# A change to a kernel

A Trainium2 kernel in raw Bass. Each change is traced through the code before it is run; then its result is given, and at the end why.

## The inputs

From the reference program:

~~~python
D_MODEL = 1024
BATCH = 1
SEQ = 1024
DEPTH = 1
HEAD_DIM = 64
NSA_HEADS = 4
NSA_KV_HEADS = 1
NSA_GROUP = NSA_HEADS // NSA_KV_HEADS
CMP_BLOCK = 32
CMP_STRIDE = 16
SEL_BLOCK = 32
SEL_TOPK = 4
WINDOW = 512
FORCE_SCORE = 1.0e4
S5_WIDTH = 256
S5_GROUP = 16
S5_GROUPS = S5_WIDTH // S5_GROUP
S5_STATE = 64
SB_HEADS = 4
D_FF = 2048
CONV_WIDTH = 3
Q_BLOCK = 128
NORM_EPS = 1e-6
NEG_INF = -1e30
N_BRANCHES = 3
NSA_Q = NSA_HEADS * HEAD_DIM
NSA_KV = NSA_KV_HEADS * HEAD_DIM
SB_WIDTH = SB_HEADS * HEAD_DIM
OFF_NSA_Q = 0
OFF_CMP = OFF_NSA_Q + NSA_Q
OFF_SEL = OFF_CMP + 2 * NSA_KV
OFF_WIN = OFF_SEL + 2 * NSA_KV
OFF_NSA_G = OFF_WIN + 2 * NSA_KV
OFF_S5 = OFF_NSA_G + NSA_HEADS * 3
OFF_SB = OFF_S5 + S5_WIDTH
OFF_MG = OFF_SB + 3 * SB_WIDTH
IN_COLS = OFF_MG + N_BRANCHES * D_MODEL
kernel_name = 'hybrid_nsa_s5_stickbreak_convffn'
~~~

The reference program's inputs, by name, type and shape:

~~~text
x: float32 [1, 1024, 1024]
norm_mix: float32 [1, 1024]
w_in: float32 [1, 1024, 4748]
nsa_q_gain: float32 [1, 64]
nsa_k_gain: float32 [1, 3, 64]
cmp_pe: float32 [1, 32, 64]
cmp_wk: float32 [1, 1, 32, 64, 64]
cmp_wv: float32 [1, 1, 32, 64, 64]
s5_a_re: float32 [1, 16, 64]
s5_a_im: float32 [1, 16, 64]
s5_log_dt: float32 [1, 16]
s5_b_re: float32 [1, 16, 64, 16]
s5_b_im: float32 [1, 16, 64, 16]
s5_c_re: float32 [1, 16, 16, 64]
s5_c_im: float32 [1, 16, 16, 64]
s5_d: float32 [1, 16, 16]
s5_w_glu: float32 [1, 256, 256]
w_br_nsa: float32 [1, 256, 1024]
w_br_s5: float32 [1, 256, 1024]
w_br_sb: float32 [1, 256, 1024]
w_out: float32 [1, 1024, 1024]
norm_ffn: float32 [1, 1024]
w_up: float32 [1, 1024, 4096]
conv_w: float32 [1, 3, 4096]
conv_b: float32 [1, 4096]
w_down: float32 [1, 2048, 1024]
~~~

## The kernel

This version passes the check below. Parts that the changes do not touch are left out, as marked.

~~~python
from contextlib import ExitStack
import concourse.bass as bass
from concourse import mybir
F32 = mybir.dt.float32
F32R = mybir.dt.float32r
BF16 = mybir.dt.bfloat16
I32 = mybir.dt.int32
ALU = mybir.AluOpType
ACT = mybir.ActivationFunctionType
AX = mybir.AxisListType
P = 128
D = 1024
L = 1024
KC = D // P
TB = L // P
HALF = 512
HD = 64
NH = 4
N_CMP = (L - 32) // 16 + 1
# ... lines 20 to 23 left out
EPS = 1e-6
NEG = -1e30
# ... lines 26 to 36 left out
PANELS = [("col", OFF_S5), ("col", OFF_S5 + P)]
# ... lines 38 to 47 left out
P_NSAMERGE = len(PANELS)
# ... lines 49 to 57 left out
def merge_panel(q):
    if q < 8:
        return P_S5MERGE + q if q < 4 else P_NSAPROJ + 5 + q - 4
    return (P_SBMERGE if q < 16 else P_NSAMERGE) + q % 8
def program(nc, x, norm_mix, w_in, nsa_q_gain, nsa_k_gain, cmp_pe, cmp_wk, cmp_wv,
# ... lines 63 to 65 left out
    with ctx:
        def sb(name, shape, dt=F32, at=ctx):
            return at.enter_context(nc.sbuf_tensor(name, shape, dt))
        def sem(name):
            return ctx.enter_context(nc.semaphore(name))
        ps = ctx.enter_context(nc.psum_tensor("ps", [P, 8, HALF], F32))
        hTh = sb("hTh", [P, KC, L], F32R)
        plain = ExitStack()
# ... lines 74 to 78 left out
        wl = sb("wl", [P, 2, SLOT], F32R)
        zero1 = sb("zero1", [P, 1])
        ident = sb("ident", [P, P])
# ... lines 82 to 88 stand in the diff
        sel_a = sb("sel_a", [P, TB, N_SEL], BF16)
        gain1 = sb("gain1", [P, KC])
        gain2 = sb("gain2", [P, KC])
        minus_gain2 = sb("minus_gain2", [P, KC])
        qgain = sb("qgain", [P, HD])
        kgain = sb("kgain", [P, 3, HD])
        peT = sb("peT", [P, 32])
        convw = sb("convw", [P, 3, 32])
        convb = sb("convb", [P, 32])
        rowss = sb("rowss", [P, 3, TB])
# ... lines 99 to 110 stand in the diff
        branch = ExitStack()
        br_h = sb("br_h", [P, 2, L], F32R, at=branch)
# ... lines 113 to 118 stand in the diff
        conv = sb("conv", [P, 2, 2, L], at=ffn)
        plain = ExitStack()
        hxh32 = sb("hxh32", [P, 12, HALF], at=plain)
        plain.close()
        hxh = sb("hxh", [P, 12, HALF], F32R, at=ffn)
        plain = ExitStack()
# ... lines 125 to 137 left out
        xn = [arena1[:, 1024 * i:1024 * (i + 1)] for i in range(6)]
# ... lines 139 to 184 left out
        STEPS = []
# ... lines 186 to 202 left out
        SB_FILLS = [(q, k) for q in range(4) for k in (range(10) if q == 0 else (0, 1, 2, 3, 8, 4, 5, 6, 7, 9))]
        def sb_fills(j):
# ... lines 205 to 208 left out
            rest = SB_FILLS[8:]
            n, w, i = len(rest), NJ - FILL0 - 8, j - FILL0 - 8
            return rest[n * i // w:n * (i + 1) // w]
        qT = arena1[:, 0:4096].rearrange("p (n h q) -> p n h q", n=TB, h=NH)
        kselT = arena1[:, 4096:5120]
        kwinT = arena1[:, 5120:6144]
# ... lines 215 to 220 stand in the diff
        kcmpT, vcmp = a3(3072, 64), a3(3136, 64)
        NB = NH * N_CMP
        pcmp = arena2[:, 0:4 * NB].rearrange("p (n h c) -> p n h c", n=4, h=NH)
# ... lines 224 to 247 left out
        def S(name):
            if name not in sems:
                sems[name] = sem(name)
            return sems[name]
# ... lines 252 to 266 left out
        for kind, arg in PANELS:
            n += n_prod(kind, arg)
            prod_after.append(n)
        def prod_before(p):
            return prod_after[p - 1] if p else 0
        landed, per_slot = [], [0, 0]
        for p, (kind, arg) in enumerate(PANELS):
# ... lines 274 to 279 stand in the diff
        def blocks(br, n):
            return list(range(max(0, n - 4), n + 1)) if br == "win" else list(range(n + 1))
        ROWS, PIECES = [], []
        for n in range(TB):
            for br in ("win", "sel"):
# ... lines 285 to 289 left out
        NPC = len(PIECES)
# ... lines 291 to 298 left out
        FILLS = 100
        fills = [("fill", k) for k in range(FILLS)]
# ... lines 301 to 308 left out
        F = lambda a, b=None: fills[a:a + 1 if b is None else b]
        PLAN = [("cmp", 0)] + F(0) + [("cmp", 1)] + F(1) + [("cmp", 2)] + F(2) + [("cmp", 3)] + F(3)
        PLAN += [("q", n) for n in range(4)] + F(4) + [("q", 4), ("q", 5)] + F(5) + [("q", 6), ("q", 7)] + F(6)
        PLAN += [("kt", 0)] + F(7, 10) + [("cs", 0)] + F(10) + [("cs", 1)] + F(11) + [("cs", 2)] + F(12) + [("cs", 3)]
        PLAN += F(13) + [("half", 0), ("soft", 0)] + F(14, 22) + [("split", 0)] + F(22, 37)
# ... lines 314 to 321 stand in the diff
                PLAN.append(("scale", ROW_END[i - LAG_SCALE]))
            if 0 <= i - LAG_T < NPC:
# ... lines 324 to 329 stand in the diff
                PLAN.append(("pv", i - LAG_PV))
            if i - LAG_OUT in N_END:
                PLAN.append(("o", N_END[i - LAG_OUT]))
# ... lines 333 to 338 stand in the diff
            return g if g < 8 else 4 + g % 4
        UP_LEFT = ["a11", "a12", "s1", "n2", "s4", "s3", "a22"]
        DN_LEFT = ["a12", "a11", "s1", "n2", "s4", "s3", "a22"]
# ... lines 342 to 390 left out
        for n, piece in enumerate(LOADS):
# ... lines 392 to 402 left out
        def landed_block(eng, piece):
            eng.wait_ge(S(f"landed{RAW_SLOT[piece]}"), RAW_COUNT[piece])
# ... lines 405 to 436 left out
        def _(eng):
            def load_x(tiles):
                for t in tiles:
                    eng.dma_start(merged[:, t, :], x[0, t * P:(t + 1) * P, :]).then_inc(S(f"landed{t}"), 16)
# ... lines 441 to 481 left out
            for p, (kind, arg) in enumerate(PANELS):
# ... lines 483 to 531 left out
                    eng.wait_ge(S("s5_y_ps"), 4)
                    load(wglu.rearrange("p (k n) -> p k n", k=2), s5_w_glu[0].rearrange("(k p) n -> p k n", p=P), "wglu_in")
                if p == P_NSAPROJ + 2:
# ... lines 535 to 540 stand in the diff
                    load_v(0)
                    load_v(1)
                if p - 2 in V_AFTER:
# ... lines 544 to 551 left out
            def load_block(piece):
                j, name = piece
                if piece in RAW_AFTER:
                    eng.wait_ge(S("fw_split"), RAW_AFTER[piece])
                if j == "dn":
                    kind, *at = DN_RIGHT[name // 8]
                    rows = slice(name % 8 * P, (name % 8 + 1) * P)
# ... lines 559 to 568 left out
                eng.dma_start(dst, src).then_inc(S(f"landed{RAW_SLOT[piece]}"), 16)
# ... lines 570 to 581 left out
            for hf in range(2):
                eng.dma_start(x2_dram[hf * HALF:(hf + 1) * HALF, :].rearrange("(t p) d -> p t d", p=P),
                              merged[:, 4 * hf:4 * hf + 4, :]).then_inc(S("x2_saved"), 16)
# ... lines 585 to 613 left out
        def _(eng):
            seq = [0]
            def then(ins):
                seq[0] += 1
                ins.then_inc(S("pool_seq"), 1)
                eng.wait_ge(S("pool_seq"), seq[0])
            def select(out_, pattern, op, fill, base, mult):
                then(eng.affine_select(out=out_, in_=out_, pattern=pattern, compare_op=op, fill=fill,
                                       base=base, channel_multiplier=mult))
# ... lines 623 to 630 left out
            def split(p, n, s_in, v_in, s_hi, s_lo):
# ... lines 632 to 636 left out
                eng.tensor_tensor(wl[:, p, 0:n], raw[:, p, 0:n], wh[:, p, 0:n].bitcast(F32),
                                  ALU.subtract).then_inc(s_lo, 1)
# ... lines 639 to 645 left out
            split_panel(0)
            split_panel(1)
            then(eng.memset(strict_mask[:, :], 0.0))
# ... lines 649 to 656 stand in the diff
            select(cmp_ok[:, :], [[-16, N_CMP]], ALU.is_ge, 0.0, -31, 1)
            then(eng.memset(sel_m[:, :, :], 1.0))
            select(sel_m[:, :, :], [[P, TB], [-32, N_SEL]], ALU.is_ge, 0.0, -32, 1)
            then(eng.memset(sel_m[:, :, 0:1], 0.0))
            then(eng.memset(sel_a[:, :, :], 0.0))
            select(sel_a[:, :, :], [[P, TB], [-32, N_SEL]], ALU.is_ge, FORCE, -32, 1)
# ... lines 663 to 674 stand in the diff
                          allow_small_or_imprecise_dtypes=True))
            then(eng.iota(kwinT[64:65, :], pattern=[[1, L]], base=0, channel_multiplier=0,
                          allow_small_or_imprecise_dtypes=True))
            then(eng.memset(kselT[96:P, :], 1.0))
            select(kselT[96:P, :], [[1, L]], ALU.is_ge, 0.0, 0, -32)
# ... lines 680 to 691 left out
            eng.memset(zero1[:, :], 0.0).then_inc(S("nsa_consts"), 1)
            eng.wait_ge(S("nsa_consts"), 1)
# ... lines 694 to 747 left out
        def _(eng):
            mm = eng.matmul
# ... lines 750 to 753 left out
            def norm_transposes(tag, hf, groups=range(KC)):
                eng.wait_ge(S("ident_ready"), 1)
                for c in groups:
                    g = hf * KC + c
                    if tag == "n2" and 8 <= g < 12:
                        eng.wait_ge(S("x2_part"), TB + g - 3)
                    elif tag == "n2" and g >= 4:
                        eng.wait_ge(S("n2lo"), 2 * g - 14 if g >= 8 else g - 3)
                    elif g >= 8:
                        eng.wait_ge(S(tag + "lo"), g - 3)
                    elif tag == "n2":
# ... lines 765 to 771 stand in the diff
            def panel_ready(p):
                eng.wait_ge(S("w_split"), p + 1)
            def col_half(p, hf, bank, part=None, low=None):
                s = p % 2
                for kc in range(KC) if part is None else (2 * part, 2 * part + 1):
# ... lines 777 to 803 left out
            def merge_piece(q, piece):
# ... lines 805 to 807 left out
                if piece < 2:
                    panel_ready(p)
                    eng.wait_ge(S("th_done"), 2 * (q - 1) + piece + 1)
                    if q == 16 and piece == 0:
                        eng.wait_ge(S("th_done"), 32)
                    if q == 16 and piece == 1:
                        eng.wait_ge(S("pT_read"), NPC)
# ... lines 815 to 818 left out
            def branch_half(q, hf):
# ... lines 820 to 829 left out
                elif q == 16:
                    eng.wait_ge(S("br_read"), 32)
                    eng.wait_ge(S("on_read"), TB)
# ... lines 833 to 846 left out
                ins.then_inc(S("cT_ps"), 1)
            def tile_transposes(hf, groups):
# ... lines 849 to 855 stand in the diff
                            eng.wait_ge(S("n1lo"), g - 3)
                        ins = eng.transpose(ps[:, n_bank(g), k * P:(k + 1) * P],
                                            xn[t % 6][:, c * P:(c + 1) * P], ident[:, :])
# ... lines 859 to 879 left out
            def lag_kernels():
                eng.wait_ge(S("e_ready"), 1)
                eng.wait_ge(S("main_free"), 9)
                for i in range(8):
                    for ri in range(2):
                        ins = mm(ps[:, 0, 32 * i:32 * i + 32], e_pow[ri][:, i, :, :].rearrange("p m c -> p (m c)"),
                                 cT[ri][:, 32 * i:32 * i + 32], start=i == 0 and ri == 0, stop=ri == 1,
                                 skip_group_check=True)
# ... lines 888 to 921 left out
            def s5_lags():
                eng.wait_ge(S("toep_in"), 16 * S5_CHUNK)
                eng.wait_ge(S("v_read"), 2)
                for b in range(4):
                    for k in range(4):
                        g = 2 * (b // 2 * 4 + k) + b % 2
                        mm(ps[:, 4 + b, k * P:(k + 1) * P], u_grp[:, g, :], toep[:, g, :], start=k == 0, stop=False,
                           skip_group_check=True)
# ... lines 930 to 973 left out
            def sb_z(j):
                g, h2, n, kb, nb, first = STEPS[2 * j]
                diag = kb + nb == n + 1
# ... lines 977 to 985 left out
                if diag:
                    for e in range(2):
                        ins = mm(ps[:, e, HALF - P:HALF], ident16[:, :], strict_mask[:, :], start=False, stop=True,
                                 skip_group_check=True)
# ... lines 990 to 999 left out
            def sb_pv(j):
                g, h2, n, kb, nb, first = STEPS[2 * j]
# ... lines 1002 to 1120 left out
            def x_free(i):
                if i < 2:
                    eng.wait_ge(S("cs_read"), 2)
                elif i - 2 in (4, 9):
                    eng.wait_ge(S("mk_read"), 1 + (i - 2) // 9)
# ... lines 1126 to 1129 left out
            for op in PLAN:
# ... lines 1131 to 1133 left out
                elif kind == "cmp":
# ... lines 1135 to 1138 left out
                    for l in range(8 * n, 8 * n + 8):
                        for b in range(2):
                            r = slice(64 * b, 64 * b + 64)
                            ins = mm(ps[0:N_CMP, 2 + b, 0:HD], cmp_in[r, l, :], cmp_w[r, l, :], start=l == 0, stop=l == 31,
                                     skip_group_check=True)
                            if l == 31:
                                ins.then_inc(S("cmp_done"), 1)
                elif kind == "kt":
                    eng.wait_ge(S("kcmp_normed"), 1)
                    eng.transpose(ps[0:HD, 2, 0:N_CMP], kcn, ident[0:N_CMP, 0:N_CMP]).then_inc(S("kcmpT_ps"), 1)
# ... lines 1149 to 1155 left out
                elif kind == "cs":
                    if n == 0:
                        eng.wait_ge(S("nsa_consts"), 1)
# ... lines 1159 to 1186 left out
                elif kind == "mk":
# ... lines 1188 to 1190 left out
                    for m in range(4):
                        ins = mm(ps[96:P, 4 + i % 2, m * P:(m + 1) * P], mbias[:, m, :], ident[:, :],
                                 start=True, stop=True, skip_group_check=True)
                    ins.then_inc(S("mk_fill"), 1)
# ... lines 1195 to 1201 stand in the diff
                        eng.wait_ge(S("pcT_read"), 8)
                        eng.wait_ge(S("cs_read"), 4)
# ... lines 1204 to 1211 stand in the diff
                    if diag:
                        ins = mm(ps[:, bank, w - P:w], ident16[:, :], diag_mask[:, :], start=False, stop=True,
                                 skip_group_check=True)
                    ins.then_inc(S("sc_fill"), 1)
                elif kind == "tp":
                    row, kb, nb, off = PIECES[n]
                    eng.wait_ge(S("p_scaled"), row + 1)
# ... lines 1219 to 1226 left out
                elif kind == "pv":
                    row, kb, nb, off = PIECES[n]
                    m, br, h = ROWS[row][:3]
                    eng.wait_ge(S("pT_read"), n + 1)
                    if br == "win" and h == 1 and off == 0:
                        if m >= 2:
                            eng.wait_ge(S("on_read"), m - 1)
                        else:
                            eng.wait_ge(S("cmp_out"), TB)
                            eng.wait_ge(S("cs_read"), 4)
# ... lines 1237 to 1247 left out
            def out_tiles(g, i, tiles):
                p = P_OUT + 4 * g + i
                panel_ready(p)
                for tb in tiles:
                    if i == 0:
# ... lines 1253 to 1258 left out
                        else:
                            eng.wait_ge(S("p_exp"), NPC)
                            eng.wait_ge(S("on_read"), TB)
# ... lines 1262 to 1280 left out
            def up_product(j, i):
                n = AT[j, i]
                eng.wait_ge(S("fw_split"), W_COUNT["low", n])
                bank = up_bank(j, ("c21", "c11", "c12", "c21", "c12", "c21", "c21")[i])
# ... lines 1285 to 1346 left out
        def _(eng):
            seq = [0]
            def then(ins):
                seq[0] += 1
                ins.then_inc(S("act_seq"), 1)
                eng.wait_ge(S("act_seq"), seq[0])
            def norm_tiles(tag, source_ready, t0, t1):
                for tb in range(t0, t1 + 1):
                    if tb < t1:
                        source_ready(tb)
# ... lines 1357 to 1367 stand in the diff
                    eng.wait_ge(S(tag + "ps"), g + 1)
                    eng.activation(hTh[:, c, hf * HALF:(hf + 1) * HALF], ps[:, n_bank(g, tag), :], ACT.Copy,
                                   scale=gain[:, c:c + 1]).then_inc(S(tag + "hi"), 1)
            def panel_high(p):
# ... lines 1372 to 1375 left out
                eng.activation(wh[:, p % 2, 0:n], raw[:, p % 2, 0:n], ACT.Copy).then_inc(S("w_hi"), 1)
# ... lines 1377 to 1379 left out
            norm_tiles("n1", x_ready, 0, 4)
# ... lines 1381 to 1383 left out
            norm_tiles("n1", x_ready, 4, TB)
            norm_high("n1", gain1, 1)
            def evac(m):
# ... lines 1387 to 1394 left out
                eng.activation(dst, ps[:, m % 4, :], ACT.Copy, scale=SCALE if 4 <= m < 8 else 1.0).then_inc(S("main_free"), 1)
# ... lines 1396 to 1426 left out
            eng.activation(g_lag, ps[:, 0, 0:256], ACT.Copy).then_inc(S("lag_read"), 1)
            for b in range(4):
                eng.wait_ge(S("wst_ps"), b + 1)
                eng.activation(w_in_st[:, b // 2, b % 2 * 4:b % 2 * 4 + 4, :].rearrange("p i n -> p (i n)"),
                               ps[:, 4 + b, :], ACT.Copy).then_inc(S("wst_read"), 1)
# ... lines 1432 to 1437 left out
            def merge_gate(q, hf):
# ... lines 1439 to 1443 left out
                elif q > 8:
                    eng.wait_ge(S("merge_done"), 2 * (q - 9) + hf + 1)
# ... lines 1446 to 1463 left out
            for j in range(NJ + 2):
# ... lines 1465 to 1477 left out
                if j in (S5_GLU + 1, S5_GLU + 3):
                    for hf in range(2):
# ... lines 1480 to 1495 stand in the diff
                    merge_gate(fill_piece(n)[0], fill_piece(n)[1] // 4)
                elif kind == "q" and n % 2:
# ... lines 1498 to 1501 left out
                elif kind == "split":
                    eng.wait_ge(S("prod"), prod_after[merge_panel(7)])
                    eng.wait_ge(S("o_read"), 4)
                    for k in range(2):
                        eng.activation(br_h[:, k, :], mixT[:, k, :], ACT.Copy).then_inc(S("mix_hi"), 1)
# ... lines 1507 to 1512 left out
                elif kind == "pc":
                    eng.wait_ge(S("pc_fill"), n + 1)
                    if n >= 2:
                        eng.wait_ge(S("pvc_done"), n - 1)
# ... lines 1517 to 1522 stand in the diff
                    if end >= 4:
                        eng.wait_ge(S("pT_ps"), end - 3)
                    else:
                        eng.wait_ge(S("pvc_done"), TB)
                        eng.wait_ge(S("mk_fill"), 2)
                    for i in range(NPC):
                        row, kb, nb, off = PIECES[i]
# ... lines 1530 to 1534 left out
                elif kind == "tp":
# ... lines 1536 to 1542 left out
                    eng.activation(pT_slot(n % 4, nb), src, ACT.Copy).then_inc(S("pT_read"), 1)
            def mixed_high(j):
                eng.wait_ge(S("merge_done"), 16 + 2 * j + 2)
                dst = first_h[:, j, :] if j < 3 else hTh[:, j, :]
                eng.activation(dst, merged[:, j, :], ACT.Copy, scale=0.5).then_inc(S("mT_hi"), 1)
# ... lines 1548 to 1555 left out
            def weight_high(n):
# ... lines 1557 to 1567 left out
                eng.activation(whf[:, w_slot(n)], raw_piece(n), ACT.Copy).then_inc(S("fw_hi"), 1)
# ... lines 1569 to 1583 left out
            def copy_x(j, i):
# ... lines 1585 to 1588 left out
                eng.activation(x_copy[:, :], ps[:, up_bank(j, "c21"), :], ACT.Copy).then_inc(S("up_copied"), 1)
# ... lines 1590 to 1593 left out
            def dn_high(f):
# ... lines 1595 to 1610 left out
                eng.activation(high, src, ACT.Copy).then_inc(S("dn_hi_x"), 1)
# ... lines 1612 to 1618 left out
            x2_ready = lambda tb: eng.wait_ge(S("x2_part"), TB + tb + 1)
            norm_tiles("n2", x2_ready, 0, 4)
# ... lines 1621 to 1623 left out
            norm_tiles("n2", x2_ready, 4, 6)
            norm_high("n2", gain2, 0, range(4, KC))
            norm_tiles("n2", x2_ready, 6, TB)
# ... lines 1627 to 1634 left out
            for c in range(4):
                eng.wait_ge(S("n2lo"), 21 + c)
                eng.activation(hxh[:, 4 + c, :], hx32[:, 4 + c, :], ACT.Copy).then_inc(S("n2hi"), 1)
            weight_high(6)
            for c in range(4):
                eng.wait_ge(S("n2lo"), 25 + c)
                eng.activation(hxh[:, c, :], hx32[:, c, :], ACT.Copy).then_inc(S("n2hi"), 1)
# ... lines 1642 to 1651 left out
            for c in range(4):
                eng.activation(hTh[:, c, T1], hxh32[:, 8 + c, :], ACT.Copy).then_inc(S("n2hi"), 1)
# ... lines 1654 to 1656 left out
            for c in range(4):
                eng.wait_ge(S("n2lo"), 37 + c)
                eng.activation(hxh[:, 8 + c, :], hx32[:, 8 + c, :], ACT.Copy).then_inc(S("n2hi"), 1)
# ... lines 1660 to 1681 left out
        def _(eng):
            seq = [0]
            tt, ts, stt = eng.tensor_tensor, eng.tensor_scalar, eng.scalar_tensor_tensor
            def then(ins):
                seq[0] += 1
                ins.then_inc(S("dve_seq"), 1)
                eng.wait_ge(S("dve_seq"), seq[0])
            def over(ap, shape):
                return ap.broadcast_to(shape)
            def norm_tiles(tag, t0, t1, before=lambda tb: None):
# ... lines 1692 to 1706 stand in the diff
                    t = slice(hf * HALF, (hf + 1) * HALF)
                    eng.wait_ge(S(tag + "hi"), g + 1)
                    stt(hTl[:, c, t], ps[:, n_bank(g, tag), :], gain[:, c:c + 1], hTh[:, c, t].bitcast(F32),
                        ALU.mult, ALU.subtract).then_inc(S(tag + "lo"), 1)
# ... lines 1711 to 1715 left out
            norm_tiles("n1", 0, 4)
            norm_low("n1", gain1, 0)
            norm_tiles("n1", 4, TB)
# ... lines 1719 to 1732 left out
            ts(sm(9), sm(10), TWO_PI / 4, None, ALU.add).then_inc(S("s5_angles"), 1)
# ... lines 1734 to 1830 left out
            ts(cT[1], ps[:, 0, 256:512], -1.0, None, ALU.mult).then_inc(S("cT_read"), 1)
            powers(e_pow, p_rev, b_bar, (ALU.subtract, ALU.add)).then_inc(S("e_ready"), 1)
# ... lines 1833 to 1850 left out
            powers(c_pow, p_nat, c_own, (ALU.add, ALU.subtract)).then_inc(S("c_pow"), 1)
# ... lines 1852 to 1907 left out
            def merge(q, halves=(0, 1)):
                p = merge_panel(q)
                th = th_s5 if q < 7 else th_nsa
                for hf in halves:
                    t = slice(hf * HALF, (hf + 1) * HALF)
# ... lines 1913 to 1918 stand in the diff
                        eng.wait_ge(S("br_read"), 2 * q + hf + 1)
                        tt(merged[:, q % 8, t], merged[:, q % 8, t], th[:, t], ALU.add
                           ).then_inc(S("merge_done"), 1)
            eng.wait_ge(S("consts"), 1)
            carries = [0]
            def sb_scan(c):
                g, h, n, kb, nb, first = STEPS[c]
# ... lines 1926 to 1935 left out
            def sb_weight(c):
                c0, e = c_left(c), c % 2
                eng.wait_ge(S("stick_done"), c + 1)
                if STEPS[c][3]:
                    carries[0] += 1
                    eng.tensor_copy(rowss[:, 0, e:e + 1], stick[e][:, c0:c0 + 1]).then_inc(S("carry"), 1)
# ... lines 1942 to 1991 left out
            sqk = sq_tmp[:, 0:1024].rearrange("p (t b d) -> p t b d", t=TB, b=2)
            eng.wait_ge(S("kv_read"), 2)
            then(tt(sqk, kvv, kvv, ALU.mult))
            then(eng.tensor_reduce(small[:, 32:48], sq_tmp[:, 0:1024].rearrange("p (a d) -> p a d", d=HD), AX.X, ALU.add))
# ... lines 1996 to 2003 stand in the diff
            then(tt(kvv, kvv, over(rk, (P, TB, 2, HD)), ALU.mult))
            tt(kvv, kvv, over(kgain[:, 1:3, :].unsqueeze(1), (P, TB, 2, HD)), ALU.mult).then_inc(S("k_normed"), 1)
            then(tt(qv, qv, over(small[:, 96:128].unsqueeze(2), (P, 32, HD)), ALU.mult))
            tt(qv, qv, over(qgain[:, :].unsqueeze(1), (P, 32, HD)), ALU.mult).then_inc(S("q_normed"), 1)
            for q in range(4, 6):
                merge(q)
            for b in range(4):
                eng.wait_ge(S("kT_ps"), b + 1)
                dst = kselT if b < 2 else kwinT
                eng.tensor_copy(dst[0:HD, (b % 2) * HALF:(b % 2 + 1) * HALF], ps[0:HD, 4 + b, :]
                                ).then_inc(S("kT_read"), 1)
            eng.wait_ge(S("cmp_done"), 1)
            eng.tensor_copy(kcn, ps[0:N_CMP, 2, 0:HD]).then_inc(S("cmp_read"), 1)
# ... lines 2017 to 2026 stand in the diff
            def compressed(hb):
                eng.wait_ge(S("nsa_consts"), 1)
                if hb:
                    eng.wait_ge(S("pc_fill"), 4)
                for i in range(2):
# ... lines 2032 to 2037 left out
                    ins.then_inc(S("cs_read"), 1)
                eng.wait_ge(S("cs_read"), 2 * hb + 2)
                pc3 = pcmp.rearrange("p n h c -> p (n h) c")
                then(eng.tensor_reduce(cmax, pc3, AX.X, ALU.max, negate=True))
                tt(pc3, pc3, over(cmax.unsqueeze(2), (P, 16, N_CMP)), ALU.add).then_inc(S("pc_sub"), 1)
            def select_blocks(hb):
# ... lines 2044 to 2070 left out
                ts(mbias, imp, -NEG, None, ALU.mult).then_inc(S("mask_ready"), 1)
            def row_max(i):
                row, kb, nb, off = PIECES[i]
# ... lines 2074 to 2077 left out
                eng.wait_ge(S("sc_fill"), i + 1)
# ... lines 2079 to 2085 left out
            def scale_row(row):
                m, br, h, end = ROWS[row]
# ... lines 2088 to 2095 left out
                first = end - (PIECES[end][3] > 0)
                p = prow(first, PIECES[end][3] + PIECES[end][2])
                ts(p, p, c, None, ALU.mult).then_inc(S("p_scaled"), 1)
            for op in PLAN:
# ... lines 2100 to 2109 left out
                elif kind == "kt":
                    eng.wait_ge(S("kcmpT_ps"), 1)
                    eng.tensor_copy(kcmpT[0:HD, 0:N_CMP], ps[0:HD, 2, 0:N_CMP]).then_inc(S("kcmp_read"), 1)
# ... lines 2113 to 2121 left out
                elif kind == "mk":
                    eng.wait_ge(S("mk_fill"), n + 1)
                    for m in range(4):
# ... lines 2125 to 2130 stand in the diff
                    scale_row(n)
                elif kind == "o":
                    end = {m: i for i, m in N_END.items()}[n]
                    eng.wait_ge(S("pv_nsa"), PV_COUNT[end])
                    eng.wait_ge(S("cmp_out"), TB)
# ... lines 2136 to 2138 left out
            eng.wait_ge(S("on_read"), TB)
            eng.wait_ge(S("prod"), prod_after[P_SBMERGE + 7])
            for k in range(2):
                then(eng.tensor_copy(br_h[:, k, :], mixT[:, k, :]))
                tt(br_l[:, k, :], mixT[:, k, :], br_h[:, k, :].bitcast(F32), ALU.subtract).then_inc(S("br_ready"), 1)
            def mixed_low(j):
                eng.wait_ge(S("mT_hi"), j + 1)
                high, low = (first_h[:, j, :], first_l[:, j, :]) if j < 3 else (hTh[:, j, :], hTl[:, j, :])
                stt(low, merged[:, j, :], 0.5, high.bitcast(F32), ALU.mult, ALU.subtract).then_inc(S("mT_lo"), 1)
# ... lines 2148 to 2163 left out
            norm_tiles("n2", 0, 4, lambda tb: x2_part(1, tb + 2) if tb < 2 else None)
# ... lines 2165 to 2167 left out
            norm_tiles("n2", 4, 6)
# ... lines 2169 to 2171 left out
            norm_tiles("n2", 6, TB)
# ... lines 2173 to 2178 left out
            def taps(j, k):
# ... lines 2180 to 2184 left out
                stt(buf[:, 1:L], src[:, 0:L - 1], w(1), buf[:, 1:L], ALU.mult, ALU.add).then_inc(S("tap1"), 1)
                eng.wait_ge(S("tap1"), 2 * j + k + 1)
                stt(buf[:, 2:L], src[:, 0:L - 2], w(0), buf[:, 2:L], ALU.mult, ALU.add).then_inc(S("up_read"), 1)
# ... lines 2188 to 2195 left out
            def h_low(g, high):
                eng.wait_ge(S("n2hi"), high)
                stt(hTl[:, g % KC, T1], ps[:, n_bank(g), :], gain2[:, g % KC:g % KC + 1],
                    hTh[:, g % KC, T1].bitcast(F32), ALU.mult, ALU.subtract).then_inc(S("n2lo"), 1)
# ... lines 2200 to 2211 left out
            for c in range(4):
                stt(hx32[:, 4 + c, :], ps[:, n_bank(12 + c), :], gain2[:, 4 + c:5 + c], hx32[:, 4 + c, :],
                    ALU.mult, ALU.subtract).then_inc(S("n2lo"), 1)
            for c in range(4):
                stt(hx32[:, c, :], ps[:, n_bank(12 + c), :], minus_gain2[:, 4 + c:5 + c], hxh32[:, 8 + c, :],
                    ALU.mult, ALU.subtract).then_inc(S("n2lo"), 1)
# ... lines 2218 to 2254 left out
            def dn_low(f):
# ... lines 2256 to 2258 left out
                tt(low, src, high.bitcast(F32), ALU.subtract).then_inc(S("dn_x"), 1)
            def dn_s3(u):
                a11, a12, a21, a22 = [act_part(k, hf, u) for hf in range(2) for k in range(2)]
                tt(a11, a11, a21, ALU.subtract).then_inc(S("dn_in_place"), 1)
            def dn_d(u):
                a11, a12, a21, a22 = [act_part(k, hf, u) for hf in range(2) for k in range(2)]
                tt(a12, a22, a12, ALU.subtract).then_inc(S("dn_in_place"), 1)
# ... lines 2266 to 2301 left out
def kernel(**inputs):
# ... lines 2303 to 2308 left out
    for name in _INS:
        a = _np.ascontiguousarray(inputs[name])
        arrays[f"in_{name}"] = a
        args.append(nc.dram_tensor(f"in_{name}", a.shape, _mybir.dt.from_np(a.dtype), kind="ExternalInput").ap())
# ... lines 2313 to 2317 left out
~~~

## The check

Each version is built for the chip and then run in the instruction-level simulator with its race detector on. The run must end, and the outputs must be finite and agree with the reference within bounds. A version can fail by a data race, a semaphore race, a deadlock, NaN or inf, wrong values, a read of memory that it has not written, or a refusal by the build. The simulator fills memory that was never written with NaN and refuses most reads of bytes that still belong to an earlier tile.

## Change 1, to the kernel above

~~~diff
--- before.py
+++ after.py
@@ -82,7 +82,7 @@
         ident16 = sb("ident16", [P, P], BF16)
         strict_mask = sb("strict_mask", [P, P], BF16)
         diag_mask = sb("diag_mask", [P, P], BF16)
-        edge_mask = sb("edge_mask", [P, P], BF16)
+        edge_mask = strict_mask
         cmp_mask = sb("cmp_mask", [P, TB, N_CMP], BF16)
         cmp_ok = sb("cmp_ok", [P, N_CMP])
         sel_m = sb("sel_m", [P, TB, N_SEL], BF16)
@@ -99,12 +99,18 @@
         gates = sb("gates", [P, TB, 12])
         small = sb("small", [P, 512])
         mix = ExitStack()
-        merged = sb("merged", [P, 8, L], at=mix)
+        plain = ExitStack()
+        merged = sb("merged", [P, 8, L], at=plain)
+        plain.close()
+        merged_r = sb("merged_r", [P, 8, L], F32R, at=mix)
         first = ExitStack()
         first_h = sb("first_h", [P, 3, L], F32R, at=first)
         first_l = sb("first_l", [P, 3, L], F32R, at=first)
         first.close()
-        arena1 = sb("arena1", [P, 6144], at=mix)
+        plain = ExitStack()
+        arena1 = sb("arena1", [P, 6144], at=plain)
+        plain.close()
+        arena1_r = sb("arena1_r", [P, 6144], F32R, at=mix)
         mixT = sb("mixT", [P, 2, L], at=mix)
         arena2 = sb("arena2", [P, 2048], at=mix)
         arena3 = sb("arena3", [P, 4112], at=mix)
@@ -113,6 +119,10 @@
         br_l = sb("br_l", [P, 2, L], F32R, at=branch)
         branch.close()
         work0 = sb("work0", [P, 4096], at=mix)
+        plain = ExitStack()
+        q_low = sb("q_low", [P, HALF], at=plain)
+        plain.close()
+        q_low_r = sb("q_low_r", [P, HALF], F32R, at=mix)
         mix.close()
         ffn = ExitStack()
         act = sb("act", [P, 10, L], at=ffn)
@@ -215,6 +225,11 @@
         sq_tmp = arena1[:, 4096:6144]
         cmp_in = arena1[:, 0:32 * N_CMP].rearrange("p (l n) -> p l n", l=32)
         cmp_w = arena1[:, 2016:4064].rearrange("p (l e) -> p l e", l=32)
+        qT_r = arena1_r[:, 0:4096].rearrange("p (n h q) -> p n h q", n=TB, h=NH)
+        kT2 = [arena1[:, 4096:5120], arena1[:, 5120:6144]]
+        kT2_r = [arena1_r[:, 4096:5120], arena1_r[:, 5120:6144]]
+        def q_pair(m, t=None):
+            return (merged_r if t is None else t)[:, 2, m % 2 * HALF:(m % 2 + 1) * HALF]
         q_tok = arena2[:, :].rearrange("p (t c) -> p t c", t=TB)
         kv_tok = a3(0, 2048).rearrange("p (t c) -> p t c", t=TB)
         kvcT = a3(2048, 1024)
@@ -274,6 +289,7 @@
             per_slot[p % 2] += 32 if kind == "merge" else 16
             landed.append(per_slot[p % 2])
         v_dram = nc.dram_tensor("v_down", (4, FF // 2, HALF), F32, kind="Internal").ap()
+        merged_dram = nc.dram_tensor("merged_keep", (3, P, L), F32, kind="Internal").ap()
         act_dram = nc.dram_tensor("act_spill", (6, P, L), F32, kind="Internal").ap()
         lag_dram = nc.dram_tensor("lag_keep", (16, 16, S5_CHUNK, 16), F32, kind="Internal").ap()
         block = ctx.enter_context(nc.Block())
@@ -314,8 +330,12 @@
         PLAN += [("pc", 0), ("pc", 1)] + F(37) + [("pvc", 0), ("pc", 2)] + F(38) + [("pvc", 1), ("pc", 3)] + F(39) + [("pvc", 2)]
         PLAN += F(40) + [("mk", 0), ("pvc", 3)] + F(41) + [("half", 1)] + F(42, 45) + [("soft", 1)] + F(45, 52)
         PLAN += [("pc", 4), ("pc", 5)] + F(52) + [("pvc", 4), ("pc", 6)] + F(53) + [("pvc", 5), ("pc", 7)] + F(54) + [("pvc", 6)]
-        PLAN += [("mk", 1), ("pvc", 7)] + F(55, 58)
-        rest = fills[58:]
+        PLAN += [("mk", 1), ("ka", 0), ("ka", 1), ("pvc", 7)] + F(55) + [("qa", 0), ("kb", 0)] + F(56) + [("kb", 1), ("qb", 0)]
+        PLAN += [("qa", 1)] + F(57, 60) + [("qb", 1)]
+        rest = fills[60:]
+        TILE_AT = {row[0]: ROWS.index(row) for row in reversed(ROWS)}
+        TILE_AT = {m: [i for i, piece in enumerate(PIECES) if piece[0] == row][0] for m, row in TILE_AT.items()}
+        PREP = {TILE_AT[m - 1] + d: (kind, m) for m in range(2, TB) for kind, d in (("qa", 1), ("qb", 4))}
         LAG_EXP, LAG_SCALE, LAG_T, LAG_PV, LAG_OUT = 1, 2, 5, 6, 7
         for i in range(NPC + LAG_OUT + 1):
             if i - LAG_SCALE in ROW_END:
@@ -324,6 +344,8 @@
                 PLAN.append(("tp", i - LAG_T))
             if i < NPC:
                 PLAN.append(("sc", i))
+            if i in PREP:
+                PLAN.append(PREP[i])
             if i - LAG_EXP in ROW_END:
                 PLAN.append(("exp", ROW_END[i - LAG_EXP]))
             if i - LAG_PV in PV_EVEN:
@@ -333,6 +355,7 @@
             take = round(len(rest) / (NPC - i)) if i < NPC else 0
             PLAN += rest[:take]
             rest = rest[take:]
+        first = {"n1": 0, "n2": TB}
         def n_bank(g, tag="n1"):
             if tag == "n2" and g < 8:
                 return g % 4
@@ -535,6 +558,14 @@
                     eng.wait_ge(S("pv_done"), NJ)
                     eng.dma_start(cmp_w[0:HD], cmp_wk[0, 0].rearrange("l d e -> d l e")).then_inc(S("cmpw_in"), 16)
                     eng.dma_start(cmp_w[HD:P], cmp_wv[0, 0].rearrange("l d e -> d l e")).then_inc(S("cmpw_in"), 16)
+                if p == merge_panel(10) + 3:
+                    eng.wait_ge(S("merge_done"), 6)
+                    for j in range(3):
+                        eng.dma_start(merged_dram[j], merged[:, j, :]).then_inc(S("merged_moved"), 16)
+                if p == P_NSAMERGE + 1:
+                    eng.wait_ge(S("sc_fill"), NPC)
+                    for j in range(3):
+                        eng.dma_start(merged[:, j, :], merged_dram[j]).then_inc(S("merged_moved"), 16)
                 if p == P_NSAMERGE + 2:
                     eng.wait_ge(S("pT_ps"), NPC)
                     eng.wait_ge(S("pv_nsa"), len(PV_OPS))
@@ -649,8 +680,6 @@
             select(strict_mask[:, :], [[-1, P]], ALU.is_gt, NEG, 0, 1)
             then(eng.memset(diag_mask[:, :], 0.0))
             select(diag_mask[:, :], [[-1, P]], ALU.is_ge, NEG, 0, 1)
-            then(eng.memset(edge_mask[:, :], 0.0))
-            select(edge_mask[:, :], [[1, P]], ALU.is_gt, NEG, 0, -1)
             then(eng.memset(cmp_mask[:, :, :], 0.0))
             select(cmp_mask[:, :, :], [[P, TB], [-16, N_CMP]], ALU.is_ge, NEG, -31, 1)
             then(eng.memset(cmp_ok[:, :], 1.0))
@@ -663,12 +692,14 @@
             select(sel_a[:, :, :], [[P, TB], [-32, N_SEL]], ALU.is_ge, -1.0, 0, 1)
             eng.memset(sel_a[:, :, 0:1], FORCE).then_inc(S("consts"), 1)
             split_panel(2)
-            eng.wait_ge(S("n1xn"), TB)
+            eng.wait_ge(S("norm_xn"), TB)
             eng.memset(s5w[:, 4096:6144], 0.0).then_inc(S("toep_zero"), 1)
             for p in range(3, P_NSAPROJ + 9):
                 split_panel(p)
             eng.wait_ge(S("normed"), 1)
             eng.wait_ge(S("w_split"), P_NSAPROJ + 9)
+            then(eng.memset(edge_mask[:, :], 0.0))
+            select(edge_mask[:, :], [[1, P]], ALU.is_gt, NEG, 0, -1)
             then(eng.memset(kselT[64:P, :], 0.0))
             then(eng.memset(kwinT[64:96, :], 0.0))
             then(eng.iota(kselT[64:65, :], pattern=[[1, L]], base=0, channel_multiplier=0,
@@ -765,7 +796,7 @@
                         eng.wait_ge(S("x2_part"), TB + g + 1)
                     for k in range(4):
                         t = 4 * hf + k
-                        eng.wait_ge(S(tag + "xn"), t + 1)
+                        eng.wait_ge(S("norm_xn"), first[tag] + t + 1)
                         ins = eng.transpose(ps[:, n_bank(g, tag), k * P:(k + 1) * P],
                                             xn[t % 6][:, c * P:(c + 1) * P], ident[:, :])
                     ins.then_inc(S(tag + "ps"), 1)
@@ -849,7 +880,7 @@
                 eng.wait_ge(S("ident_ready"), 1)
                 for k in range(4):
                     t = 4 * hf + k
-                    eng.wait_ge(S("n1xn"), t + 1)
+                    eng.wait_ge(S("norm_xn"), t + 1)
                     for c in groups:
                         g = hf * KC + c
                         if g >= 8 and k == 0:
@@ -1195,7 +1226,12 @@
                 elif kind == "sc":
                     row, kb, nb, off = PIECES[n]
                     m, br, h = ROWS[row][:3]
-                    kT, rows = (kselT, P) if br == "sel" else (kwinT, HD + 1)
+                    b, rows = (0, P) if br == "sel" else (1, HD + 1)
+                    if n == TILE_AT[m]:
+                        eng.wait_ge(S("nsa_own"), m + 3)
+                        eng.wait_ge(S("nsa_moved"), 32 + 16 * max(2, m + 1))
+                    if n == 0:
+                        eng.wait_ge(S("nsa_lo"), 2)
                     if n >= 3:
                         eng.wait_ge(S("p_exp"), n - 2)
                     else:
@@ -1204,8 +1240,11 @@
                         eng.wait_ge(S("mk_read"), 2)
                     bank, w = 4 + n % 3, nb * P
                     edge, diag = br == "win" and kb == m - 4, kb + nb == m + 1
-                    ins = mm(ps[:, bank, 0:w], qT[0:rows, m, h, :], kT[0:rows, kb * P:kb * P + w],
-                             start=True, stop=not (edge or diag), skip_group_check=True)
+                    keys = slice(kb * P, kb * P + w)
+                    mm(ps[:, bank, 0:w], q_pair(m)[:, h * P:(h + 1) * P], merged_r[:, b, keys], start=True, stop=False,
+                       skip_group_check=True)
+                    ins = mm(ps[:, bank, 0:w], qT_r[0:rows, m, h, :], kT2_r[b][0:rows, keys],
+                             start=False, stop=not (edge or diag), skip_group_check=True)
                     if edge:
                         ins = mm(ps[:, bank, 0:P], ident16[:, :], edge_mask[:, :], start=False, stop=not diag,
                                  skip_group_check=True)
@@ -1357,11 +1396,11 @@
                         if tb >= 6:
                             eng.wait_ge(S(tag + "ps"), 8)
                         eng.activation(xn[tb % 6], merged[:, tb, :], ACT.Square,
-                                       accum_out=rowss[:, 0, tb:tb + 1]).then_inc(S(tag + "ss"), 1)
+                                       accum_out=rowss[:, 0, tb:tb + 1]).then_inc(S("norm_ss"), 1)
                     if tb > t0:
-                        eng.wait_ge(S(tag + "ms"), tb)
+                        eng.wait_ge(S("norm_ms"), first[tag] + tb)
                         eng.activation(rowss[:, 1, tb - 1:tb], rowss[:, 1, tb - 1:tb], ACT.Sqrt
-                                       ).then_inc(S(tag + "rt"), 1)
+                                       ).then_inc(S("norm_rt"), 1)
             def norm_high(tag, gain, hf, groups=range(KC)):
                 for c in groups:
                     g = hf * KC + c
@@ -1480,16 +1519,16 @@
                         k = j - S5_GLU - 1 + hf
                         eng.wait_ge(S("glu_ps"), k + 1)
                         eng.activation(gl[k], ps[:, 6 + hf, :], ACT.Sigmoid).then_inc(S("glu_sig"), 1)
-            eng.wait_ge(S("qk_ms"), 1)
-            eng.activation(small[:, 48:96], small[:, 0:48], ACT.Sqrt).then_inc(S("qk_rt"), 1)
+            eng.wait_ge(S("key_ms"), 1)
+            eng.activation(small[:, 48:96], small[:, 0:48], ACT.Sqrt).then_inc(S("key_rt"), 1)
             eng.wait_ge(S("kv_read"), 2)
             eng.activation(gates[:, :, :].rearrange("p a b -> p (a b)"), gates[:, :, :].rearrange("p a b -> p (a b)"),
                            ACT.Sigmoid).then_inc(S("gates_ready"), 1)
             for q in range(4, 6):
                 for hf in range(2):
                     merge_gate(q, hf)
-            eng.wait_ge(S("kc_ms"), 1)
-            eng.activation(small[0:N_CMP, 162:163], small[0:N_CMP, 161:162], ACT.Sqrt).then_inc(S("kc_rt"), 1)
+            eng.wait_ge(S("key_ms"), 2)
+            eng.activation(small[0:N_CMP, 162:163], small[0:N_CMP, 161:162], ACT.Sqrt).then_inc(S("key_rt"), 1)
             for op in PLAN:
                 kind, n = op[0], op[1]
                 if kind == "fill" and fill_piece(n)[1] in (3, 7):
@@ -1517,6 +1556,27 @@
                     i = n + n // 4
                     eng.activation(pcT[n % 2][0:N_CMP, :], ps[0:N_CMP, 4 + i % 2, :], ACT.Copy
                                    ).then_inc(S("pcT_read"), 1)
+                elif kind == "ka":
+                    eng.wait_ge(S("merged_moved"), 48)
+                    eng.wait_ge(S("nsa_consts"), 1)
+                    eng.activation(merged_r[0:HD, n, :], kT2[n][0:HD], ACT.Copy).then_inc(S("nsa_hi"), 1)
+                elif kind == "kb":
+                    r = slice(HD, P if n == 0 else 96)
+                    eng.activation(kT2_r[n][r], kT2[n][r], ACT.Copy).then_inc(S("nsa_own"), 1)
+                    eng.wait_ge(S("nsa_hi"), n + 1)
+                    eng.dma_start(merged[HD:P, n, :], merged[0:HD, n, :]).then_inc(S("nsa_moved"), 16)
+                elif kind == "qa":
+                    if n >= 2:
+                        eng.wait_ge(S("sc_fill"), TILE_AT[n - 1])
+                    else:
+                        eng.wait_ge(S("cs_read"), 4)
+                    eng.activation(q_pair(n)[0:HD], qT[0:HD, n, :, :].rearrange("p h q -> p (h q)"), ACT.Copy
+                                   ).then_inc(S("nsa_hi"), 1)
+                elif kind == "qb":
+                    eng.wait_ge(S("nsa_lo"), n + 3)
+                    eng.wait_ge(S("mk_read"), 1 + n // 4)
+                    eng.activation(qT_r[:, n, :, :], qT[:, n, :, :], ACT.Copy).then_inc(S("nsa_own"), 1)
+                    eng.dma_start(q_pair(n, merged)[HD:P], q_low[0:HD]).then_inc(S("nsa_moved"), 16)
                 elif kind == "exp":
                     end = ROWS[n][3]
                     eng.wait_ge(S("max_ready"), n + 1)
@@ -1692,15 +1752,15 @@
                 for tb in range(t0, t1 + 1):
                     if tb < t1:
                         before(tb)
-                        eng.wait_ge(S(tag + "ss"), tb + 1)
+                        eng.wait_ge(S("norm_ss"), first[tag] + tb + 1)
                         ts(rowss[:, 1, tb:tb + 1], rowss[:, 0, tb:tb + 1], 1.0 / D, EPS, ALU.mult, ALU.add
-                           ).then_inc(S(tag + "ms"), 1)
+                           ).then_inc(S("norm_ms"), 1)
                     if tb > t0:
                         t = tb - 1
-                        eng.wait_ge(S(tag + "rt"), t + 1)
+                        eng.wait_ge(S("norm_rt"), first[tag] + t + 1)
                         then(eng.reciprocal(rowss[:, 2, t:t + 1], rowss[:, 1, t:t + 1]))
                         ts(xn[t % 6], merged[:, t, :], rowss[:, 2, t:t + 1], None, ALU.mult
-                           ).then_inc(S(tag + "xn"), 1)
+                           ).then_inc(S("norm_xn"), 1)
             def norm_low(tag, gain, hf, groups=range(KC)):
                 for c in groups:
                     g = hf * KC + c
@@ -1913,6 +1973,8 @@
                     bank = 6 if q < 4 else 2 if 8 <= q < 16 else 6 + hf if q < 6 else 2 + hf
                     eng.wait_ge(S("th_done"), 2 * q + hf + 1)
                     eng.wait_ge(S("prod"), prod_before(p) + branch_prod(q, hf))
+                    if q == 16:
+                        eng.wait_ge(S("merged_moved"), 96)
                     dst = merged[:, q % 8, t] if q < 8 else th[:, t]
                     stt(dst, th[:, t], 1.0, ps[:, bank, :], ALU.add, ALU.mult).then_inc(S("br_read"), 1)
                     if q >= 8:
@@ -1996,8 +2058,8 @@
             then(tt(sqq, qv, qv, ALU.mult))
             eng.tensor_reduce(small[:, 0:32], sqq, AX.X, ALU.add).then_inc(S("normed"), 1)
             eng.wait_ge(S("normed"), 1)
-            ts(small[:, 0:48], small[:, 0:48], 1.0 / HD, EPS, ALU.mult, ALU.add).then_inc(S("qk_ms"), 1)
-            eng.wait_ge(S("qk_rt"), 1)
+            ts(small[:, 0:48], small[:, 0:48], 1.0 / HD, EPS, ALU.mult, ALU.add).then_inc(S("key_ms"), 1)
+            eng.wait_ge(S("key_rt"), 1)
             then(eng.reciprocal(small[:, 96:144], small[:, 48:96]))
             then(ts(small[:, 96:128], small[:, 96:128], SCALE, None, ALU.mult))
             rk = small[:, 128:144].rearrange("p (t b o) -> p t b o", t=TB, o=1)
@@ -2017,10 +2079,10 @@
             eng.wait_ge(S("cmp_read"), 1)
             then(tt(kcsq, kcn, kcn, ALU.mult))
             then(eng.tensor_reduce(small[0:N_CMP, 160:161], kcsq, AX.X, ALU.add))
-            ts(small[0:N_CMP, 161:162], small[0:N_CMP, 160:161], 1.0 / HD, EPS, ALU.mult, ALU.add).then_inc(S("kc_ms"), 1)
+            ts(small[0:N_CMP, 161:162], small[0:N_CMP, 160:161], 1.0 / HD, EPS, ALU.mult, ALU.add).then_inc(S("key_ms"), 1)
             eng.wait_ge(S("cmp_done"), 2)
             eng.tensor_copy(vcmp[0:N_CMP, :], ps[0:N_CMP, 3, 0:HD]).then_inc(S("cmp_read"), 1)
-            eng.wait_ge(S("kc_rt"), 1)
+            eng.wait_ge(S("key_rt"), 2)
             then(eng.reciprocal(small[0:N_CMP, 163:164], small[0:N_CMP, 162:163]))
             stt(kcn, kcn, small[0:N_CMP, 163:164], kgain[0:N_CMP, 0, :], ALU.mult, ALU.mult).then_inc(S("kcmp_normed"), 1)
             eng.wait_ge(S("gates_ready"), 1)
@@ -2125,6 +2187,15 @@
                         ins = eng.tensor_copy(qT[96:P, 4 * n + m, :, :],
                                               over(ps[96:P, 4 + n % 2, m * P:(m + 1) * P].unsqueeze(1), (32, NH, P)))
                     ins.then_inc(S("mk_read"), 1)
+                elif kind == "ka":
+                    eng.wait_ge(S("nsa_hi"), n + 1)
+                    tt(kT2_r[n][0:HD], kT2[n][0:HD], merged[0:HD, n, :], ALU.subtract).then_inc(S("nsa_lo"), 1)
+                elif kind == "qa":
+                    eng.wait_ge(S("nsa_hi"), n + 3)
+                    if n:
+                        eng.wait_ge(S("nsa_moved"), 32 + 16 * n)
+                    tt(q_low_r[0:HD], qT[0:HD, n, :, :].rearrange("p h q -> p (h q)"), q_pair(n, merged)[0:HD],
+                       ALU.subtract).then_inc(S("nsa_lo"), 1)
                 elif kind == "sc":
                     row_max(n)
                 elif kind == "scale":
~~~

### Trace

1. The hunks in order.
 - `edge_mask = strict_mask`: one 256-byte buffer fewer.
 - `merged_r`, `arena1_r`, `q_low_r`: F32R names over F32 buffers; `q_low` adds 2 KiB after `work0`.
 - `qT_r`, `kT2`, `kT2_r`, `q_pair`: views; `q_pair` takes a half of `merged[:, 2]`.
 - `merged_dram`: DRAM [3, 128, 1024].
 - PLAN: `ka`, `kb`, `qa`, `qb`, `TILE_AT`, `PREP`; name `first`.
 - Sync queue: saves and restores `merged` 0..2, `merged_moved`.
 - Pool: the edge mask is built later.
 - Norm semaphores fold into `norm_*`, and `qk_*`/`kc_*` into `key_*`.
 - `sc`: two F32R products, with `nsa_own`, `nsa_moved`, `nsa_lo`.
 - ACT and DVE: branches for the new ops; merge 16 waits for 96.

2. Shared mask. Can Pool overwrite `strict_mask` while `sb_z` still multiplies by it? Pool rebuilds it after `eng.wait_ge(S("normed"), 1)`. DVE raises `normed` after its stick-breaking scans and weights, which consume all the `sb_z` results. The two writes go through `then`, and `nsa_consts` follows them; PE waits on that at `("cs", 0)`, before any edge product. Closed by those two waits.

3. Aliases and space. Each plain buffer is released just before its F32R namesake is allocated, with the same size, so the addresses agree. `br_h` and `br_l` need 2·2·1024·4 = 16384 bytes, exactly `work0`, so `q_low` lies beyond them. Growth is 2048 − 256 = 1792 bytes if mix is the larger overlay. SLOT and several allocations are left out, so the total cannot be formed.

4. Folded norm counters. `first` gives 0 for n1 and 8 for n2. Trips: n1 tile 0 waits `norm_ss` ≥ 1, tile 7 waits 8, n2 tile 0 waits 9, n2 tile 7 waits 16. Each counter has one incrementing engine. Pool's `norm_xn` ≥ TB is met after n1's eighth tile. `key_ms` goes 1 then 2, both from DVE, and the second comes after DVE waited `key_rt` 1. The name `first` replaces a closed ExitStack; the printed rebindings sit in nested functions. Whether an unprinted line of an engine body rebinds it cannot be read.

5. Saving `merged`. Fills are 100 = ten panels of ten pieces, q = 6..15. Merges q = 8, 9, 10 raise `merge_done` to 6 and finish blocks 0, 1, 2; q = 11..15 touch blocks 3..7. The save waits for 6 and adds 48. Is ACT's `ka` wait for 48 a cycle? `ka` stands after F(54), inside q = 11; q = 10 ends with fill 49. The save stands at panel q = 13, whose raw slot needs only the split of q = 11, already consumed by F(50). No cycle in the printed order.

6. Restoring. It waits `sc_fill` ≥ NPC at panel q = 17. NPC: each head has 12 window and 12 selected pieces over the tiles, so 4·24 = 96. The 40 remaining fills spread over 96 trips; the last one is taken at i = 95, after `sc` 95. Hence q = 17's high part, which needs the buffer that q = 15 uses, cannot be demanded before the last score. The restore raises 48 to 96; DVE waits 96 at q = 16, and 17 and 18 follow in order. The restore cannot start before the save landed, since scores depend on `ka`. Closed.

7. Counters of the split. `nsa_hi`: ka0 1, ka1 2, qa m gives m+3. `nsa_lo` runs alike. `nsa_own`: kb0 1, kb1 2, qb m gives m+3. `nsa_moved`: 16, 32, then 48 + 16m. `sc` tile 0 waits own 3 and moved 64; tile 1 own 4 and 64; tile 4 own 7 and 112; tile 7 own 10 and 160. All agree.

8. Several DMAs share `nsa_moved`. The Trainium skill's DMA page warns that a later DMA's partial increments can fill an earlier one's count. Could 64 be met by qb2's increments? qb2 is issued after `nsa_lo` 5, and DVE's qa2 waits `nsa_moved` 64 first. qa1 waits 48, and qb1 is issued only after `nsa_lo` 4. So every waited value is the total issued by then. That `max(2, m + 1)` makes tile 0 wait for qb1 as well keeps it so.

9. Overwrites. qa m ≥ 2 reuses the half of tile m−2: it waits `sc_fill` ≥ `TILE_AT[m-1]`, all pieces before tile m−1. `q_low_r` is rewritten after 32+16m, so qb m−1 has been read. qb m rounds `qT` in place after `nsa_lo` m+3, when DVE has read the original, and after `mk_read` 1 + m//4, so mask rows 96..127 are in. Compressed scores still need unrounded `qT`: `cs_read` 4 closes that. `ka` DVE replaces key rows 0..63 after `nsa_hi`; `kb` handles rows 64 up, disjoint.

10. Order and cycles around PREP. `qa m` is at `TILE_AT[m-1]+1`, `qb m` at +4; every tile has at least eight pieces, so both precede `("sc", TILE_AT[m])`. ACT's qa waits on PE scores earlier in PLAN; DVE's qa waits on ACT's qa at the same place; ACT's qb waits on DVE. For the start: qa0, kb0, kb1, qb0, qa1, qb1; DVE qa1 waits 48, issued by ACT before its own qa1. No wait points forward.

11. Values. Product one: rows 0..63 q-high × k-high, rows 64..127 q-low × k-high copied down. Product two: q rounded × k-low plus rows 64 up, masks and positions. Missing is only low × low. Key row 64 holds integers to 1023 and rows 96..127 zeros and ones. `qT` row 64 is filled in left-out lines. Window rows stop at 65, inside `kb`'s 64..95. `start` is true only on the first product of the bank, one group.

12. Legality. DVE's subtractions take both inputs from partition 0. ACT starts at partition 64 on up to 64 rows. DMAs go out from the ACT queue with F32 names on both sides, so there is no cast; the Trainium skill ties casting DMAs to GpSimd. Matmul outputs are at most 512 columns, one bank. The moved rows reach F32R matmuls through the F32 alias; their source values were rounded by the F32R writes.

13. Weighing. No printed line gives a fault. The riskiest new access is the DMA of `q_low` into `q_pair` rows 64..127 with a shared counter, closed by `eng.wait_ge(S("nsa_moved"), 32 + 16 * max(2, m + 1))` with DVE's wait in `qa`. Left over are the unseen space total and the reused name `first`. The forecast is a pass.

Verdict before the run: it passes the check (chance of passing: 75 in 100).

### Result

The version read memory that it had not written, or went out of bounds.

~~~text
RuntimeError: Attempt to read data for sbuf tensor merged (id: 32) accessed memory that's potentially conflicting with
  - merged_r (line 68, 
~~~

## Trying a fix

The message says that a read under the name `merged` touched bytes that `merged_r` holds; it is cut, so the instruction is not named. The two names share addresses, and the kernel may switch between them only when a new write precedes the read. ACT's `ka` writes `merged_r[0:HD, n, :]`. DVE's `ka` then reads `merged[0:HD, n, :]`, and so does the DMA in `kb`. Those lines of the change set the fault off. The same slip stands in DVE's `qa`, in the DMA that reads `q_low` after `q_low_r` was written, and, reversed, where DMAs write rows 64 to 127 as `merged` and PE reads them as `merged_r`. A repair has to read under the name last written while keeping F32 for the DMAs. Bitcasting the F32R names, as `hTh` already is, does both; F32R destinations would cast.

~~~diff
--- before.py
+++ after.py
@@ -1565,5 +1565,6 @@
                     eng.activation(kT2_r[n][r], kT2[n][r], ACT.Copy).then_inc(S("nsa_own"), 1)
                     eng.wait_ge(S("nsa_hi"), n + 1)
-                    eng.dma_start(merged[HD:P, n, :], merged[0:HD, n, :]).then_inc(S("nsa_moved"), 16)
+                    eng.dma_start(merged_r[HD:P, n, :].bitcast(F32), merged_r[0:HD, n, :].bitcast(F32)
+                                  ).then_inc(S("nsa_moved"), 16)
                 elif kind == "qa":
                     if n >= 2:
@@ -1577,5 +1578,6 @@
                     eng.wait_ge(S("mk_read"), 1 + n // 4)
                     eng.activation(qT_r[:, n, :, :], qT[:, n, :, :], ACT.Copy).then_inc(S("nsa_own"), 1)
-                    eng.dma_start(q_pair(n, merged)[HD:P], q_low[0:HD]).then_inc(S("nsa_moved"), 16)
+                    eng.dma_start(q_pair(n)[HD:P].bitcast(F32), q_low_r[0:HD].bitcast(F32)
+                                  ).then_inc(S("nsa_moved"), 16)
                 elif kind == "exp":
                     end = ROWS[n][3]
@@ -2190,10 +2192,11 @@
                 elif kind == "ka":
                     eng.wait_ge(S("nsa_hi"), n + 1)
-                    tt(kT2_r[n][0:HD], kT2[n][0:HD], merged[0:HD, n, :], ALU.subtract).then_inc(S("nsa_lo"), 1)
+                    tt(kT2_r[n][0:HD], kT2[n][0:HD], merged_r[0:HD, n, :].bitcast(F32), ALU.subtract
+                       ).then_inc(S("nsa_lo"), 1)
                 elif kind == "qa":
                     eng.wait_ge(S("nsa_hi"), n + 3)
                     if n:
                         eng.wait_ge(S("nsa_moved"), 32 + 16 * n)
-                    tt(q_low_r[0:HD], qT[0:HD, n, :, :].rearrange("p h q -> p (h q)"), q_pair(n, merged)[0:HD],
+                    tt(q_low_r[0:HD], qT[0:HD, n, :, :].rearrange("p h q -> p (h q)"), q_pair(n)[0:HD].bitcast(F32),
                        ALU.subtract).then_inc(S("nsa_lo"), 1)
                 elif kind == "sc":
~~~

Every read of the split operands now uses the name of the last write, and both sides of each DMA stay F32. The restore writes `merged` whole in blocks 0 to 2 before DVE reads them. No count or address moves. The new risk is that the build refuses an F32 DMA into a buffer that F32R products read. A smaller one is a left-out line that reads `arena1` after its F32R writes. Neither shows in the printed code, so a pass is likelier than not. Chance of passing: 70 in 100.

The patched version passed the check.

The run confirms that reading and writing these bytes under the F32R names clears the refusal, and that the build accepts these F32 DMAs through a bitcast. It does not test the four edits apart, and the patched version was not run on a chip. Addresses, values and waits are as before, so the patch satisfies the ownership check without changing the program's work. It gives up no overlap or part of the change; the plain `q_low` and the parameter `t` of `q_pair` are left unused.

## Why change 1 failed

The rule that decides the case is the check's own: the simulator "refuses most reads of bytes that still belong to an earlier tile". Before the change `merged` had no F32R namesake, so each of its reads found its own bytes.

On the printed code a chip would read the same bytes in the same semaphore order, so only the checker objects; the failing version on a chip is not run.

The trace in hindsight. Step 12 is true in what it says but stopped short: "The moved rows reach F32R matmuls through the F32 alias; their source values were rounded by the F32R writes." It asked whether the values were right and never which name owned the bytes at each read. Step 3 had stopped at "the addresses agree", which is the very condition that lets the two names conflict. Step 9 traced the `ka` and `qa` reads for overwriting only.

The diff prints ACT's write and DVE's read of the same rows under different names. The kernel's own lines show the accepted form: `wh[:, p, 0:n].bitcast(F32)` and `hTh[:, c, t].bitcast(F32)` read an F32R tensor under its own name.

Step 13's "No printed line gives a fault" was false, and the step ranked the shared counter of the `q_low` DMA as the riskiest access. That counter stays in the patched version; in that DMA the patch changed only the names.

To carry over. Where a change lays a second tensor over the bytes of a released one, follow each byte by the name that last wrote it and check that the next read, by an engine or a DMA, uses that name or a bitcast of it.
